# A change to a kernel

A Trainium2 kernel in raw Bass. Each change is traced through the code before it is run; then its result is given, and at the end why.

## The inputs

From the reference program:

~~~python
D_MODEL = 1024
BATCH = 1
SEQ = 256
DEPTH = 2
N_MIXERS = 2
SB_HEADS = 16
SB_HEAD_DIM = D_MODEL // SB_HEADS
Q_BLOCK = 128
RET_HEADS = 8
RET_QK_DIM = D_MODEL // RET_HEADS
RET_V_DIM = 2 * RET_QK_DIM
RET_CHUNK = 128
ROPE_BASE = 10000.0
N_EXPERTS = 16
N_GROUPS = 4
EXPERTS_PER_GROUP = N_EXPERTS // N_GROUPS
TOP_K = 2
D_EXPERT = D_MODEL // 2
N_SB = (DEPTH + 1) // 2
N_RET = DEPTH // 2
DEEPNORM_ALPHA = (2 * DEPTH) ** 0.25
DEEPNORM_BETA = (8 * DEPTH) ** -0.25
LN_EPS = 1e-5
DEPTH_2 = 1
SSM_WIDTH = D_MODEL // 2
SSM_GROUP = 16
SSM_GROUPS = SSM_WIDTH // SSM_GROUP
SSM_STATE = 64
DT_MIN = 1e-3
DT_MAX = 1e-1
ATTN_HEADS = 8
ATTN_KV_HEADS = 2
HEAD_DIM = 64
ATTN_WIDTH = ATTN_HEADS * HEAD_DIM
IDX_HEADS = 8
IDX_DIM = 32
TOPK_MAX = 256
ROPE_THETA = 10000.0
NEG_BIG = -1e30
PEER_HEADS = 8
PEER_KEYS = 128
PEER_EXPERTS = PEER_KEYS * PEER_KEYS
PEER_KEY_DIM = 128
PEER_TOPK = 16
PEER_CHUNK = 128
NORM_EPS = 1e-6
IN_WIDTH = sum(IN_SPLITS)
_drawn_inputs = setup_inputs
def setup_inputs(seed=0):
    out = dict(first_inputs(seed))
    for name, value in second_inputs(seed + 1).items():
        if name != "x":
            out[name + "_2"] = value
    return out
def setup_inputs(seed=0):
    import zlib
    import numpy as np
    out = dict(_drawn_inputs(seed))
    spreads = {}
    factors = {'ret_gn_g': 2.8,
     'a_re_2': 200.0,
     'norm_f_g_2': 22.945,
     'a_im_2': 30.376,
     'log_dt_2': 30.824,
     'b_re_2': 37.92,
     'b_im_2': 37.152,
     'c_re_2': 35.232,
     'c_im_2': 38.168}
    for name, (base, spread) in spreads.items():
        noise = np.random.default_rng([zlib.crc32(name.encode()), seed]).standard_normal(out[name].shape)
        drawn = base * np.exp(spread * noise) if base else spread * noise
        out[name] = __import__('jax').numpy.asarray(drawn.astype(out[name].dtype))
    for name, factor in factors.items():
        out[name] = (out[name] * factor).astype(out[name].dtype)
    return out
~~~

## The kernel

This version passes the check below. Parts that the changes do not touch are left out, as marked.

~~~python
from contextlib import ExitStack
import concourse.bass as bass
import numpy as np
from concourse import mybir
from concourse.alu_op_type import AluOpType as ALU
F32 = mybir.dt.float32
BF16 = mybir.dt.bfloat16
I32 = mybir.dt.int32
F32R = mybir.dt.float32r
U32 = mybir.dt.uint32
ACT = mybir.ActivationFunctionType
AX = mybir.AxisListType
P = 128
T = 256
# ... lines 15 to 24 left out
SB_HEADS = 16
SB_DIM = D // SB_HEADS
# ... lines 27 to 44 left out
MODS = 3 * KD
SPLIT_K = 2 * KD
FIRST_MODS = [(0, p) for p in range(MODS)] + [(1, p) for p in range(MODS)] + [(2, p) for p in range(SPLIT_K)]
LATER_MODS = [(2, p) for p in range(SPLIT_K, MODS)] + [(3, p) for p in range(MODS)]
# ... lines 49 to 53 left out
class Core:
    def __init__(self, nc, ctx, inputs):
# ... lines 56 to 59 left out
        self.bank = ctx.enter_context(nc.psum_tensor("bank", [P, 8, 512], F32))
        self.consts = self.sb("consts", [P, 7, P])
        self.ident = self.consts[:, 0, :]
        self.tri_neg = self.consts[:, 1, :]
        self.ones_neg = self.consts[:, 2, :]
# ... lines 65 to 75 left out
    def sb(self, name, shape, dt=F32):
        return self.ctx.enter_context(self.nc.sbuf_tensor(name, shape, dt))
# ... lines 78 to 96 left out
def fetch_chunks(sp, K, upto):
    upto = min(upto, CHUNKS)
    for n in range(K.fetched, upto):
        if n >= RING:
            sp.wait_ge(K.chunk_used, n - RING + 1)
        size = SHORT.get(n, CHUNK)
        sp.dma_start(K.ring[:, n % RING, 0:size], K.A["stream"][n, :, 0:size]).then_inc(K.landed[n % RING], 16)
    K.fetched = max(K.fetched, upto)
def wait_chunk(pe, K, n):
    pe.wait_ge(K.landed[n % RING], 16 * (n // RING + 1))
def feature_product(pe, K, n, xT, bank0, slot=None, land=None):
# ... lines 108 to 116 left out
def token_product(pe, K, n, xT, banks, cols=COLS, kt=KD, start=True, stop=True):
# ... lines 118 to 126 left out
    def __init__(self, K, scope, name, n0, x=None, x_done=False):
        split = lambda n, shape: scope.enter_context(K.nc.sbuf_tensor(f"{name}_{n}", [P] + shape, F32R))
        self.K, self.n0 = K, n0
# ... lines 130 to 205 left out
def first_buffers(K, scope):
    sb = lambda n, shape, dt=F32: scope.enter_context(K.nc.sbuf_tensor(n, shape, dt))
    K.hT = sb("hT", [P, KD, T])
    K.mod = sb("mod", [P, 3 * D])
    K.ring = sb("ring", [P, RING, CHUNK])
    K.c_row = sb("c_row", [P, D])
    K.mods, K.mod_bias = sb("mods", [P, 4, MODS]), sb("mod_bias", [P, 4, MODS])
    K.ln_cols, K.cols = sb("ln_cols", [P, 2, 4, KD]), sb("cols", [P, 2, KD])
    K.router, K.router_b = sb("router", [P, KD, EXPERTS]), sb("router_b", [P, EXPERTS])
def split_buffers(K, scope):
    K.halves = scope.enter_context(K.nc.sbuf_tensor("halves", [P, 2, KD * T], F32R))
    K.x_hi, K.x_lo = (K.halves[:, i, :].rearrange("p (k t) -> p k t", k=KD) for i in range(2))
class Modulations:
    def __init__(self, K, scope, name, blocks, slots):
        self.K, self.blocks, self.slots = K, blocks, slots
        self.ring = scope.enter_context(K.nc.sbuf_tensor(f"{name}_mod_ring", [P, slots, D], F32))
        self.junk = K.mod[:, D:2 * D].bitcast(BF16).rearrange("p (b k) -> p b k", b=2)
        self.landed = [K.sem(f"{name}_mod_in{i}") for i in range(slots)]
        self.used = K.sem(f"{name}_mod_used")
    def fetch(self, sp, first, last):
        for b in range(first, last):
            if b >= self.slots:
                sp.wait_ge(self.used, b - self.slots + 1)
            row, p = self.blocks[b]
            sp.dma_start(self.ring[:, b % self.slots, :], self.K.A["ada_t"][row, p]).then_inc(self.landed[b % self.slots], 16)
    def fold(self, dve, first, last):
        c_wide = self.K.bank[:, 6:8, :].rearrange("p b c -> p (b c)")
        for b in range(first, last):
            row, p = self.blocks[b]
            dve.wait_ge(self.landed[b % self.slots], 16 * (b // self.slots + 1))
            if b >= 2:
                dve.wait_ge(self.used, b - 1)
            dve.tensor_tensor_reduce(out=self.junk[:, b % 2, :], in0=self.ring[:, b % self.slots, :], in1=c_wide, scale=1.0, scalar=0.0,
                                     op0=ALU.mult, op1=ALU.add, accum_out=self.K.mods[:, row, p:p + 1]).then_inc(self.used, 1)
def norm_columns(dve, c, K, norm, row):
    c.do(dve.tensor_tensor(K.mods[:, row, 0:SPLIT_K], K.mods[:, row, 0:SPLIT_K], K.mod_bias[:, row, 0:SPLIT_K], ALU.add))
    shift, scale = (K.mods[:, row, i:SPLIT_K:2] for i in range(2))
# ... lines 243 to 245 left out
class GateRow:
    def __init__(self, K, name, row, banks):
        self.K, self.row, self.banks = K, row, banks
        self.column, self.diagonal, self.made, self.taken = (
            K.sem(f"{name}_gate_{s}") for s in ("column", "diagonal", "made", "taken"))
        self.diag = K.mod[:, 0:D].rearrange("p (k f) -> p k f", k=KD)
    def vector(self, dve):
        gate = self.K.mods[:, self.row, SPLIT_K:MODS]
        dve.tensor_tensor(gate, gate, self.K.mod_bias[:, self.row, SPLIT_K:MODS], ALU.add).then_inc(self.column, 1)
    def scalar_diagonal(self, act, ks=range(KD)):
        act.wait_ge(self.column, 1)
        for k in ks:
            gate = self.K.mods[:, self.row, SPLIT_K + k:SPLIT_K + k + 1]
            act.activation(self.diag[:, k, :], self.K.ident, ACT.Copy, scale=gate).then_inc(self.diagonal, 1)
    def tensor(self, pe):
        pe.wait_ge(self.diagonal, KD)
        for i in range(2):
            pe.matmul(self.K.bank[:, self.banks + i, :], self.K.ones_neg, self.diag[:, 4 * i:4 * i + 4, :], start=True,
# ... lines 264 to 291 left out
    def __init__(self, K, scope, name, s, split=False, last=False, by_half=False):
        self.K, self.s, self.split, self.last, self.by_half = K, s, split, last, by_half
# ... lines 294 to 311 left out
        K, mine = self.K, slice(tt * P, (tt + 1) * P)
# ... lines 313 to 327 left out
        K, c, s, cols = self.K, self.c, self.s, slice(half * 512, (half + 1) * 512)
# ... lines 329 to 336 left out
        K, c, s = self.K, self.c, self.s
# ... lines 338 to 344 left out
        K, c, mine = self.K, self.c, slice(tt * P, (tt + 1) * P)
# ... lines 346 to 358 left out
def stick_breaking_stage(K):
    nc = K.nc
    n0 = START["sb_in"]
    W = T + P
    act_done, dve_done, q_zeroed, zeroed = (K.sem(f"sb_{s}") for s in ("act_done", "dve_done", "q_zeroed", "v_zeroed"))
    with ExitStack() as stage:
        sb = lambda n, s: stage.enter_context(nc.sbuf_tensor(f"sb_{n}", s, F32))
        oT = sb("oT", [P, KD, T])
        mods = Modulations(K, stage, "sb", FIRST_MODS, 6)
        heads = stage.enter_context(ExitStack())
        sb = lambda n, s: heads.enter_context(nc.sbuf_tensor(f"sb_{n}", s, F32))
        qz = sb("qz", [P, SB_HEADS, T])
        kT = sb("kT", [P, KD, T])
# ... lines 372 to 378 stand in the diff
            c_in, small_in, c_wide, turned, cols_ready, h_raw, h_made, x_high, x_low, bias_ready, chain = (
                K.sem(f"ada_{s}") for s in ("c_in", "small_in", "c_wide", "turned", "cols", "h_raw", "h", "x_high", "x_low",
                                            "bias", "dve"))
            @block.sync
            def _(sp):
                sp.dma_start(K.c_row[:], K.A["c_row"].to_broadcast([P, D])).then_inc(c_in, 16)
                sp.dma_start(K.mod_bias[:], K.A["ada_b"]).then_inc(small_in, 16)
                fetch_chunks(sp, K, n0 + 1)
                mods.fetch(sp, 0, FIRST)
                fetch_chunks(sp, K, n0 + RING)
                for j in range(6):
                    mods.fetch(sp, FIRST + STEP * j, FIRST + STEP * (j + 1))
                    fetch_chunks(sp, K, n0 + j + 1 + RING)
                mods.fetch(sp, HEAD_MODS, HEAD_MODS + mods.slots)
            @block.gpsimd
            def _(pool):
                pool.memset(qz[:], 0.0).then_inc(q_zeroed, 1)
                pool.memset(vz[:], 0.0).then_inc(zeroed, 1)
                products.low(pool, n0, True)
                for k in range(KD):
                    pool.wait_ge(x_high, k + 1)
                    pool.tensor_tensor(K.x_lo[:, k, :], K.hT[:, k, :], K.x_hi[:, k, :].bitcast(F32), ALU.subtract).then_inc(x_low, 1)
                for j in range(1, 6):
                    products.low(pool, n0 + j, j < 4)
            @block.tensor
            def _(pe):
                pe.wait_ge(K.loaded, 32)
                for k in range(KD):
                    for tt in range(TT):
# ... lines 408 to 421 left out
                    if j < 4:
                        products.feature_product(pe, n0 + j, b)
                    else:
                        products.token_product(pe, n0 + j, [K.bank[:, b + tt, :] for tt in range(TT)])
            def empty(eng, i, done):
                def scaled(out, src, scale):
                    if i == 0:
                        return eng.activation(out, src, ACT.Copy, scale=scale)
                    return eng.tensor_scalar(out, src, scale, None, ALU.mult)
                eng.wait_ge(q_zeroed, 1)
                for j in range(6):
                    if i == 0 and j < 5:
# ... lines 434 to 440 stand in the diff
                        "p (c t) -> p c t", c=2)
                    eng.wait_ge(K.chunk_used, n0 + j + 1)
                    if 2 <= j < 4:
                        c = 4 * (j - 2) + 2 * i
                        scaled(kT[:, c:c + 2, :], src.rearrange("p (c t) -> p c t", c=2), 1.0).then_inc(done, 1)
                        continue
                    for half in range(2):
                        lo = half * SB_DIM
                        if j < 2:
                            head = 8 * j + 4 * i + half
                            last = scaled(qz[lo:lo + SB_DIM, head:head + 3:2, :],
                                          pair[lo:lo + SB_DIM, :, :], SB_DIM ** -0.5)
# ... lines 453 to 458 left out
            def _(act):
# ... lines 460 to 470 left out
                                   ACT.Copy).then_inc(h_raw, 1)
                products.high(act, n0, True)
                act.wait_ge(bias_ready, 1)
                for k in range(KD):
                    act.wait_ge(mods.used, 2 * k + 2)
                    for i in range(2):
                        one = K.mods[:, 0, 2 * k + i:2 * k + i + 1]
                        act.activation(one, one, ACT.Identity, bias=K.mod_bias[:, 0, 2 * k + i:2 * k + i + 1]).then_inc(cols_ready, 1)
                    act.wait_ge(cols_ready, 2 * k + 2)
                    act.wait_ge(h_raw, 4)
                    act.activation(K.hT[:, k, :], K.hT[:, k, :], ACT.Identity,
                                   bias=K.mods[:, 0, 2 * k:2 * k + 1], scale=K.mods[:, 0, 2 * k + 1:2 * k + 2]).then_inc(h_made, 1)
# ... lines 483 to 488 stand in the diff
                dve.wait_ge(small_in, 16)
                c.step(dve.tensor_scalar(K.mod_bias[:, :, 1:SPLIT_K:2], K.mod_bias[:, :, 1:SPLIT_K:2], 1.0, None, ALU.add))
                c.do(dve.tensor_scalar(K.mod_bias[:, :, SPLIT_K:MODS], K.mod_bias[:, :, SPLIT_K:MODS], 1.0, None, ALU.add))
                dve.sem_inc(bias_ready, 1)
                dve.wait_ge(c_wide, 1)
                mods.fold(dve, 0, FIRST)
                empty(dve, 1, dve_done)
        z_made, z_abs, soft, sp_made, sp_masked, s_made, a_made, a_masked, o_made, o_done = (
            K.sem(f"sb_{s}") for s in ("z_made", "z_abs", "soft", "sp_made", "sp_masked", "s_made", "a_made",
                                       "a_masked", "o_made", "o_done"))
        act_chain = K.sem("sb_act")
# ... lines 500 to 507 stand in the diff
            def _(sp):
# ... lines 509 to 536 stand in the diff
                        if h % 2 == 0 and pair >= 2:
                            pe.wait_ge(o_done, pair - 1)
                        pe.wait_ge(a_masked, h + 1)
                        parts = [(out, vz[:, 0, h, :], a[:, 0:T]), (out[:, P:T], vz[:, 1, h, :], a[:, T:W])]
                        for n, (o, v, prob) in enumerate(parts if h % 2 == 0 else parts[::-1]):
                            last = pe.matmul(o, v, prob, start=(h % 2 == 0 and n == 0), stop=(h % 2 == 1 and n == 1),
                                             skip_group_check=True)
# ... lines 544 to 551 stand in the diff
                        if h >= NB:
# ... lines 553 to 567 stand in the diff
                        act.wait_ge(z_abs, i + 1)
                        if i >= NB:
                            act.wait_ge(sp_made, i - NB + 1)
# ... lines 571 to 593 stand in the diff
        with ExitStack() as scope, nc.Block() as block:
            s = scope.enter_context(nc.sbuf_tensor("sb_norm_s", [P, TT, D], F32))
            norm = LayerNorm(K, scope, "sb", s)
            gate = GateRow(K, "sb", 0, 4)
            chain = K.sem("sb_out_dve")
            @block.sync
            def _(sp):
                mods.fetch(sp, REST + mods.slots, len(FIRST_MODS))
                fetch_chunks(sp, K, next_start("sb_out") + RING)
            @block.tensor
            def _(pe):
                def product(tt, dh):
                    wait_chunk(pe, K, n_out + dh)
# ... lines 607 to 624 left out
                router_logits(pe, K, norm, 1)
            @block.scalar
            def _(act):
                gate.scalar_diagonal(act)
                gate.scalar_take(act)
                for tt in range(TT):
                    norm.scalar_std(act, tt)
                    norm.scalar_take(act, tt)
            @block.vector
            def _(dve):
                c = Chain(dve, chain)
                dve.wait_ge(mods.used, REST)
                dve.wait_ge(K.small_loaded, 48)
# ... lines 638 to 651 stand in the diff
                norm.vector_var(dve, 1)
                norm.vector_norm(dve, 1)
                norm.vector_take(dve, 1)
def moe_stage(K, layer):
    nc = K.nc
    name = f"moe{layer}"
    n0, n_end = START[name], next_start(name)
    s_ = lambda s: K.sem(f"{name}_{s}")
    exp_ready, exp_made, group_ready, ranks_made, weights_ready, flag_ready = (
        s_(s) for s in ("exp_ready", "exp_made", "group", "ranks", "weights", "flag"))
    silu_done, prod_done, hidden_done, chain, spread, copied = (
        s_(s) for s in ("silu", "prod", "hidden", "dve", "spread", "copied"))
    with ExitStack() as stage:
# ... lines 665 to 1022 left out
        def tensor_dense(pe):
# ... lines 1024 to 1040 left out
            for n in range(EXPERTS // 2):
                if n >= 4:
                    pe.wait_ge(copied, n - 3)
                pe.matmul(K.bank[:, n % 4, :], K.ones_neg, diag[:, 2 * n:2 * n + 2, :], start=True,
# ... lines 1045 to 1116 left out
        with nc.Block() as block:
# ... lines 1118 to 1144 left out
            def _(pe):
# ... lines 1146 to 1152 left out
                pe.matmul(K.bank[:, 1, 0:GROUPS], K.tri_neg, group[:, 0, :], start=True, stop=False)
                pe.matmul(K.bank[:, 1, 0:GROUPS], K.ones_neg, group[:, 1, :], start=False, stop=True)
                pe.matmul(K.bank[:, 2, 0:GROUPS], K.tri_neg, group[:, 1, :], start=True, stop=True)
                pe.matmul(K.bank[:, 3, 0:GROUPS], K.ones_neg, group[:, 0, :], start=True, stop=False)
                pe.matmul(K.bank[:, 3, 0:GROUPS], K.ones_neg, group[:, 1, :], start=False, stop=True).then_inc(ranks_made, 1)
# ... lines 1158 to 1173 left out
            def _(act):
# ... lines 1175 to 1178 left out
                act.activation(gated_s[:, 0:1], K.ident[:, 0:1], ACT.Exp)
                act.wait_ge(exp_ready, 1)
                act.activation(ex[:], pr[:], ACT.Exp).then_inc(exp_made, 1)
# ... lines 1182 to 1185 left out
                act.activation(col[:, 5, :], col[:, 4, :], ACT.Exp).then_inc(exp_made, 1)
# ... lines 1187 to 1261 left out
def retention_stage(K):
# ... lines 1263 to 1268 left out
    s_made, decayed, o_made, o_copied, gn_in, centred = (
        s_(s) for s in ("s_made", "decayed", "o_made", "o_copied", "gn_in", "centred"))
    var_ready, std_ready, out_ready, turned, x_high, x_low, rows_in = (
        s_(s) for s in ("var", "std", "out", "turned", "x_high", "x_low", "rows_in"))
    with ExitStack() as stage:
# ... lines 1274 to 1284 left out
        mods = Modulations(K, stage, "ret", LATER_MODS, 3)
# ... lines 1286 to 1296 left out
        W = T + P
        FOLDS = {j: (3 * (j - FROM), min(3 * (j - FROM + 1), len(LATER_MODS))) for j in range(FROM, CH)}
        s_b = scr[:, :, 0:W]
# ... lines 1300 to 1305 left out
        with nc.Block() as block:
            @block.sync
            def _(sp):
# ... lines 1309 to 1312 left out
                for j in range(CH):
                    if j + 1 in FOLDS:
                        mods.fetch(sp, *FOLDS[j + 1])
# ... lines 1316 to 1324 left out
            def _(pe):
                def swap(n):
                    pe.wait_ge(act_done if n % 2 == 0 else dve_done, n // 2 + 1)
                    if n >= 2:
                        pe.wait_ge(rotated, n - 1)
                    pe.matmul(K.bank[:, 6 + n % 2, :], K.swap128, qkT[:, 2 * n:2 * n + 2, :], start=True,
                              stop=True).then_inc(swapped, 1)
                def scores(h):
                    pe.wait_ge(rotated, 5 + h // 2)
                    if h >= 1:
                        pe.wait_ge(decayed, h)
                    qT, kT = qkT[:, h, :], qkT[:, KD + h, :]
                    pe.matmul(K.bank[:, 4, 0:T], kT[:, 0:P], qT, start=True, stop=True)
                    pe.matmul(K.bank[:, 4, T:W], kT[:, P:T], qT[:, P:T], start=True, stop=True).then_inc(s_made, 1)
                def values(h):
# ... lines 1340 to 1347 left out
                    pe.matmul(K.bank[:, 5, RET_V:], s[:, T:W], v[:, h, 1, :], start=False, stop=True).then_inc(o_made, 1)
# ... lines 1349 to 1360 left out
                for j in range(4):
# ... lines 1362 to 1365 left out
                    if j >= 1:
                        swap(2 * (j - 1))
                        swap(2 * (j - 1) + 1)
                for j in range(4, 12):
# ... lines 1370 to 1372 left out
                    for i, h in enumerate(heads_of(j)):
                        scores(h)
# ... lines 1375 to 1381 left out
                    if j == 4:
                        swap(6)
                        swap(7)
# ... lines 1385 to 1461 left out
            def _(dve):
# ... lines 1463 to 1468 left out
                def rotate(n):
                    x = qkT[:, 2 * n:2 * n + 2, :]
                    two = lambda r: trig[:, r, :].unsqueeze(1).to_broadcast([P, 2, T])
                    s2 = scr[:, n % 2, :].rearrange("p (c t) -> p c t", c=2)
                    dve.wait_ge(swapped, n + 1)
                    c.step(dve.tensor_tensor(s2, K.bank[:, 6 + n % 2, :].rearrange("p (c t) -> p c t", c=2), two(1), ALU.mult))
                    c.do(dve.tensor_tensor(x, x, two(0), ALU.mult))
                    dve.tensor_tensor(x, x, s2, ALU.add).then_inc(rotated, 1)
                def fade(h):
                    dve.wait_ge(s_made, h + 1)
# ... lines 1479 to 1482 left out
                    dve.tensor_tensor(s[:, T:W], K.bank[:, 4, T:W], decay[:, h, 0:P], ALU.mult).then_inc(decayed, 1)
# ... lines 1484 to 1522 left out
                for j in range(CH):
# ... lines 1524 to 1529 left out
                    folds = [(b, b + 1) for b in range(*FOLDS.get(j, (0, 0)))]
                    if heads_of(j):
                        first, second = heads_of(j)
                        fade(first)
                        mods.fold(dve, *folds[0])
                        fade(second)
                        moments(first)
                        mods.fold(dve, *folds[1])
                        moments(second)
                        mods.fold(dve, *folds[2])
                        centre((first, second))
                    else:
                        if pair_of(j) is not None:
                            open_pair(pair_of(j))
                        for b in folds:
                            mods.fold(dve, *b)
# ... lines 1546 to 1561 left out
                    if 1 <= j <= 4:
                        rotate(2 * (j - 1))
                        rotate(2 * (j - 1) + 1)
                dve.wait_ge(mods.used, len(LATER_MODS))
# ... lines 1566 to 1576 left out
def rms_norm_turn_stage(K, name, gain, before=None, load=None, room=None, out=None):
# ... lines 1578 to 1627 left out
class Second:
    def __init__(self, K, scope, scan):
        self.K = K
        NT = S5_TILES
# ... lines 1632 to 1641 left out
        self.par, self.col = sb("s5_par", [P, 3, NT]), sb("s5_col", [P, 16, NT])
        self.c_in, self.c_parts = sb("s5_c_in", [P, 2, NT, 16]), sb("s5_c_parts", [P, 4, NT, 16])
        self.d_skip = sb("s5_d_skip", [P, 4])
        self.steps, self.quarter = sb("s5_steps", [P, T]), sb("s5_quarter", [P, 1])
        self.first_tables = sb("s5_tables_a", [P, NT * T])
        self.top, self.mx, self.total = sb("dsa_top", [P, 8]), sb("dsa_mx", [P, 2, 2]), sb("dsa_total", [P, 2, 2])
        self.ss, self.eps = sb("norm2_ss", [P, 2 * TT]), sb("norm2_eps", [P, 1])
        self.bz, self.cz = sb("s5_bz", [P, 2, NT, P], scan), sb("s5_cz", [P, 2, NT, P], scan)
        self.par_in, self.c_loaded, self.rope_in = (K.sem(f"second_{n}") for n in ("par_in", "c_in", "rope_in"))
        self.b_in = [K.sem(f"second_b_in{i}") for i in range(4)]
        self.rope = K.c_row[:].rearrange("p (a b t) -> p a b t", a=2, b=2)
    def more_tables(self, scope):
        self.last_tables = scope.enter_context(self.K.nc.sbuf_tensor("s5_tables_b", [P, S5_TILES * T], F32))
    def load(self, sp):
        A = self.K.A
        for i, n in enumerate(("a_re", "a_im", "log_dt")):
            sp.dma_start(self.par[:, i, :], A[n]).then_inc(self.par_in, 16)
        for j in range(0, S5_TILES, 4):
            sp.dma_start(self.bz[:, :, j:j + 4, :], A["b_channel"][:, :, j:j + 4, :]).then_inc(self.b_in[j // 4], 16)
            if j == 0:
                for i, n in enumerate(("c_re", "c_im")):
                    sp.dma_start(self.c_in[:, i, :, :], A[n]).then_inc(self.c_loaded, 16)
        sp.dma_start(self.rope[:, 0, :, :], A["rope64"]).then_inc(self.rope_in, 16)
        sp.dma_start(self.rope[:, 1, :, :], A["rope32"]).then_inc(self.rope_in, 16)
        sp.dma_start(self.d_skip[:], A["d_skip"]).then_inc(self.rope_in, 16)
def gate_halves(j):
    return range(3 * (j - 8) // 2, 3 * (j - 7) // 2)
def second_mixer_stage(K, S, queries):
    nc = K.nc
    NT = S5_TILES
    n_in, n_gates, n_glu, n_last, n_ssm, n_attn, n_out = (
        START[n] for n in ("in2", "gates", "w_glu", "last_gate", "ssm_up", "attn_up", "w_out2"))
    s_ = lambda s: K.sem(f"mix_{s}")
    unit_made, unit_taken, short_made, swapped, rotated, zeroed, chain = (
        s_(s) for s in ("unit_made", "unit_taken", "short_made", "swapped", "rotated", "zeroed", "dve"))
    angle_ready, angle_done, coef_ready, steps_ready, pool_chain, c_ready = (
        s_(s) for s in ("angle_ready", "angle_done", "coef", "steps", "pool", "c_ready"))
    abs_made = s_("abs")
    turns_made, frac_made, tab_done, bu_made, bu_used, s_ready, y_made, y_taken = (
        s_(s) for s in ("turns", "frac", "tab", "bu_made", "bu_used", "states", "y_made", "y_taken"))
    group_made, group_taken, gelu_done, sig_done, y_ready, gates_open, ssm_made, ssm_taken = (
        s_(s) for s in ("group_made", "group_taken", "gelu", "sig", "y_ready", "gates_open", "ssm_made", "ssm_taken"))
    idx_made, relu_done, score_ready, score_masked, pick_ready, pick_masked = (
# ... lines 1685 to 1692 left out
    tab_parts = [part[:].rearrange("p (j i t) -> p j i t", j=NT // 2, i=2) for part in (S.first_tables, S.last_tables)]
# ... lines 1694 to 1705 left out
    kT = S.yaT[:, 0:2, :]
    C = lambda i: S.col[:, i, :]
    units = [(tt, j) for tt in range(TT) for j in range(4)]
    pair = lambda n: [S.qT[:, 0:2, :], S.qT[:, 2:4, :], kT, S.qiT[:]][n]
    halves = lambda a: a.rearrange("p (c t) -> p c t", c=2)
    own = lambda tt: slice(tt * P, (tt + 1) * P)
    with nc.Block() as block:
# ... lines 1713 to 1720 left out
        def _(pool):
# ... lines 1722 to 1729 left out
            wide = lambda i: C(i).unsqueeze(2).to_broadcast([P, NT, 16])
# ... lines 1731 to 1754 left out
        def _(pe):
            def unit(i):
                n, q = n_in + i // 4, i % 4
                if q == 0:
                    wait_chunk(pe, K, n)
                if i >= 4:
                    pe.wait_ge(unit_taken, i - 3)
                w = K.ring[:, n % RING, :].rearrange("p (k c) -> p k c", k=KD)
                for k in range(KD):
                    last = pe.matmul(K.bank[:, UNIT_BANKS[q], 0:T], w[:, k, q * P:(q + 1) * P], K.hT[:, k, :],
                                     start=(k == 0), stop=(k == KD - 1))
                last.then_inc(K.chunk_used if q == 3 else unit_made, 1)
# ... lines 1767 to 1789 left out
            def swap(n):
                pe.wait_ge(unit_taken, (6, 8, 12, 12)[n])
                if n >= 1:
                    pe.wait_ge(rotated, n)
                out = K.bank[:, 5, :]
                if n == 2:
                    pe.matmul(out[:, 0:T], K.swap64, kT[:, 0, :], start=True, stop=True)
                    pe.matmul(out[:, T:], K.swap32, kT[:, 1, :], start=True, stop=True).then_inc(swapped, 1)
                else:
                    pe.matmul(out, K.swap32 if n == 3 else K.swap64, pair(n), start=True, stop=True).then_inc(swapped, 1)
# ... lines 1800 to 1826 left out
                    pe.wait_ge(relu_done, n - 1)
                for r in range(2):
                    h = first + r
                    last = pe.matmul(K.bank[:, n % 2, r * T:r * T + (tt + 1) * P], S.qiT[:, h // 4, own(tt)],
                                     S.kiz[:, h % 4, 0:(tt + 1) * P], start=True, stop=True)
                last.then_inc(idx_made, 1)
            for i in range(4):
                unit(i)
            inputs_of(0)
            unit(4)
            for j in range(NT):
                if j >= 1:
                    outputs_of(j - 1)
                if j + 1 < NT:
                    inputs_of(j + 1)
                if j in (3, 4):
                    swap(j - 3)
                if j in (8, 9):
                    swap(j - 6)
                if j < 7:
                    unit(5 + j)
                if j == 7:
                    short(0)
                    short(1)
                if j >= 8:
                    for h in gate_halves(j):
                        gate_half(h // 2, n_gates + h // 4, h % 2)
                if j >= 12:
                    index(2 * (j - 12))
                    index(2 * (j - 12) + 1)
            outputs_of(NT - 1)
            def logits(n):
                tt, j = units[n]
                if n < 2:
                    pe.wait_ge(bu_used, NT)
                else:
                    pe.wait_ge(l_used, n - 1)
                for h in range(2):
                    last = pe.matmul(K.bank[:, 2 + n % 2, h * T:h * T + (tt + 1) * P], S.qT[:, j, own(tt)],
                                     S.kz[:, h, 0:(tt + 1) * P], start=True, stop=True)
# ... lines 1867 to 1977 left out
        def _(act):
# ... lines 1979 to 1989 left out
            def take_unit(i):
# ... lines 1991 to 1995 left out
                to = (S.uT[:, q, :] if n == 0 else S.qT[:, q, :] if n == 1 else
                      (kT[:, 0, :], S.qiT[:, 0, :], S.qiT[:, 1, :], kT[:, 1, :])[q])
# ... lines 1998 to 2027 left out
            act.activation(C(0), S.par[:, 2, :], ACT.Exp).then_inc(angle_done, 1)
            act.wait_ge(angle_ready, 1)
            act.activation(C(2), C(1), ACT.Exp).then_inc(angle_done, 1)
# ... lines 2031 to 2037 left out
            take_unit(2)
            take_unit(3)
            turns(4, 8)
            tables(1)
            take_unit(4)
            turns(8, 16)
            tables(2)
            take_unit(5)
            tables(3)
            take_unit(6)
            tables(4)
            for i in range(7, 12):
                take_unit(i)
            take_short(0)
            take_short(1)
            for j in range(8, NT):
                for h in gate_halves(j):
                    if h % 2:
                        take_gate(h // 2, n_gates + h // 4, h // 4, ACT.Copy)
                if j >= 12:
                    relu(2 * (j - 12))
                    relu(2 * (j - 12) + 1)
            act.wait_ge(y_taken, 4)
            act.activation(S.yT[:], S.yT[:], ACT.Gelu_apprx_tanh).then_inc(gelu_done, 1)
            act.wait_ge(group_made, 4)
            act.activation(sig[:, 0:2, :], halves(K.bank[:, 6, :]), ACT.Sigmoid).then_inc(group_taken, 1)
            act.wait_ge(K.chunk_used, n_glu + 1)
            act.activation(sig[:, 2:4, :], halves(K.bank[:, 7, :]), ACT.Sigmoid).then_inc(group_taken, 1)
            act.wait_ge(group_taken, 8)
            act.sem_inc(sig_done, 1)
            act.activation(gates[:, 0, :, :], gates[:, 0, :, :], ACT.Sigmoid).then_inc(gates_open, 1)
            act.activation(gates[:, 1, :, 0:COLS], gates[:, 1, :, 0:COLS], ACT.Sigmoid).then_inc(gates_open, 1)
            def exponentials(n):
# ... lines 2071 to 2073 left out
                for h in range(2):
                    last = act.activation(lg[:, n % 2, h, 0:w], lg[:, n % 2, h, 0:w], ACT.Exp, bias=S.mx[:, n % 2, h:h + 1],
# ... lines 2076 to 2127 left out
        def _(dve):
# ... lines 2129 to 2193 left out
            def rotate(n):
                x, s2 = pair(n), scr[:, 1, :, :]
                which = S.rope[:, 1 if n == 3 else 0, :, :]
                two = lambda r: which[:, r, :].unsqueeze(1).to_broadcast([P, 2, T])
                if n == 2:
                    two = lambda r: S.rope[:, :, r, :]
                dve.wait_ge(S.rope_in, 48)
                dve.wait_ge(swapped, n + 1)
                c.step(dve.tensor_tensor(s2, halves(K.bank[:, 5, :]), two(1), ALU.mult))
                c.do(dve.tensor_tensor(x, x, two(0), ALU.mult))
                if n != 2:
                    dve.tensor_tensor(x, x, s2, ALU.add).then_inc(rotated, 1)
                    dve.wait_ge(rotated, n + 1)
                    return
                dve.wait_ge(zeroed, 3)
                for h in range(2):
                    r = slice(64 * h, 64 * h + 64)
                    c.step(dve.tensor_tensor(S.kz[r, h, :], kT[r, 0, :], s2[r, 0, :], ALU.add))
                for h in range(4):
                    r = slice(32 * h, 32 * h + 32)
                    last = dve.tensor_tensor(S.kiz[r, h, :], kT[r, 1, :], s2[r, 1, :], ALU.add)
                    if h < 3:
                        c.step(last)
                last.then_inc(rotated, 1)
                c.settle()
                dve.wait_ge(rotated, n + 1)
# ... lines 2220 to 2239 left out
                c.do(dve.match_replace(work[:, 0:w], S.top[:], src, TAKEN))
            def picked(tt):
                w = (tt + 1) * P
                c.do(dve.tensor_scalar(work[:, 0:w], work[:, 0:w], 0.5 * TAKEN, -NEG, ALU.is_lt, ALU.mult))
                dve.tensor_scalar(bias[:, tt, 0:w], work[:, 0:w], NEG, None, ALU.add).then_inc(pick_ready, 1)
                dve.wait_ge(pick_ready, tt + 1)
            angles()
            fractions(0)
            coefficients()
            fractions(1)
            for j in range(NT):
                tile(j)
                if j % 4 == 0 and j:
                    take(j // 4 - 1)
                if j < 3:
                    fractions(j + 2)
                if j in (4, 5):
                    rotate(j - 4)
                if j in (9, 10):
                    rotate(j - 7)
                if j >= 13:
                    weigh(2 * (j - 13))
                    weigh(2 * (j - 13) + 1)
            take(3)
            weigh(6)
            weigh(7)
            for r in range(SEL // 8):
                pick_round(0, r)
            picked(0)
            dve.wait_ge(gelu_done, 1)
            dve.wait_ge(sig_done, 1)
            dve.tensor_tensor(S.yT[:], S.yT[:], sig, ALU.mult).then_inc(y_ready, 1)
            def scores(n):
                tt, j = units[n]
                w = (tt + 1) * P
                if j == 0:
                    dve.wait_ge(pick_masked, tt + 1)
                dve.wait_ge(l_made, n + 1)
                if n >= 2:
                    dve.wait_ge(p_turned, n - 1)
                x = lg[:, n % 2, :, 0:w]
                dve.scalar_tensor_tensor(x, K.bank[:, 2 + n % 2, :].rearrange("p (h s) -> p h s", h=2)[:, :, 0:w], 0.125,
                                         bias[:, tt, 0:w].unsqueeze(1).to_broadcast([P, 2, w]), ALU.mult,
                                         ALU.add).then_inc(l_used, 1)
                dve.wait_ge(l_used, n + 1)
                c.do(dve.tensor_reduce(S.mx[:, n % 2, :], x, AX.X, ALU.max))
                dve.tensor_scalar(S.mx[:, n % 2, :], S.mx[:, n % 2, :], -1.0, None, ALU.mult).then_inc(max_ready, 1)
# ... lines 2287 to 2306 left out
            for i in range(len(units) + 2):
                if i < len(units):
                    scores(i)
# ... lines 2310 to 2379 left out
class ValueRoom:
    def __init__(self, K):
        self.K = K
    def row(self, scope, name, dt, width=D, side="right"):
        return scope.enter_context(self.K.nc.sbuf_tensor(f"peer_{name}", [P, width], dt, side=side))
# ... lines 2385 to 2394 left out
class ExpertKeys:
# ... lines 2396 to 2422 left out
    def fetch(self, sp, n):
        sp.dma_start(self.u[:, n % U_SLOTS, :, :], self.K_A["peer_u"][n]).then_inc(self.u_in[n % U_SLOTS], 16)
# ... lines 2425 to 2435 left out
def peer_query_stage(K, S, products, scores, first):
    nc = K.nc
    n_wq, n_keys = START["peer_wq"], START["peer_keys"]
    act_done, dve_done, s_made = (K.sem(f"peerq_{s}") for s in ("act_done", "dve_done", "s_made"))
    with ExitStack() as stage, nc.Block() as block:
        qT = S.first_tables[:].rearrange("p (h t) -> p h t", t=T)
        @block.sync
        def _(sp):
            fetch_chunks(sp, K, CHUNKS)
            sp.wait_ge(products.used, 4 * products.Q)
            for n in range(U_SLOTS):
                first.fetch(sp, n)
        @block.tensor
        def _(pe):
# ... lines 2450 to 2453 left out
            for n in range(8):
# ... lines 2455 to 2462 left out
                last.then_inc(s_made, 1)
# ... lines 2464 to 2470 left out
        def _(act):
# ... lines 2472 to 2476 left out
            for n in range(0, 8, 2):
                act.wait_ge(s_made, n + 1)
                act.activation(scores[:, n // 4, n % 4 * 512:(n % 4 + 1) * 512], K.bank[:, n, :], ACT.Copy)
            first.first_high(act)
        @block.vector
        def _(dve):
# ... lines 2483 to 2485 left out
            for n in range(1, 8, 2):
                dve.wait_ge(s_made, n + 1)
                dve.tensor_copy(scores[:, n // 4, n % 4 * 512:(n % 4 + 1) * 512], K.bank[:, n, :])
# ... lines 2489 to 2494 left out
def peer_stage(K, first, scores, scores_scope, h_hi, h_lo, h_scope, over, stage, route, out):
# ... lines 2496 to 2509 left out
    v = [scores[:, 0, 1024:2048], scores[:, 1, 1024:2048], u_slot[1]]
# ... lines 2511 to 2519 left out
    a_hot, b_hot = (scores[:, i, 0:2 * QT * P].rearrange("p (b q i) -> p b q i", b=2, q=QT) for i in range(2))
# ... lines 2521 to 2535 left out
    with nc.Block() as block:
# ... lines 2537 to 2566 left out
        def _(pe):
# ... lines 2568 to 2580 left out
            def unit(m, b):
                pe.wait_ge(a_ready, m + 1)
                pe.wait_ge(b_ready, m + 1)
                pe.wait_ge(g_used, m + 1)
                for q in range(QT):
                    last = pe.matmul(K.bank[:, 3 + b, q * P:(q + 1) * P], a_hot[:, b, q, :], b_hot[:, b, q, :],
                                     start=True, stop=True)
                last.then_inc(g_made, 1)
# ... lines 2589 to 2594 left out
            with pe.Fori(0, EARLY // (2 * U_SLOTS)) as g:
                for r in range(2 * U_SLOTS):
                    n = g * (2 * U_SLOTS) + (EARLY + r)
                    tile(n, r % U_SLOTS, taken, g * (2 * U_SLOTS) + (r + 1))
                    unit(g * (2 * U_SLOTS) + r, r % 2)
            for r in range(EARLY // (2 * U_SLOTS) * 2 * U_SLOTS, PK - EARLY):
                tile(EARLY + r, r % U_SLOTS, taken, r + 1)
                if r < UNITS:
                    unit(r, r % 2)
# ... lines 2604 to 2640 left out
        def _(act):
# ... lines 2642 to 2657 left out
            for tt in range(TT):
                act.wait_ge(exp_ready, tt + 1)
                act.activation(sel[:, 2, tt, :], sel[:, 2, tt, :], ACT.Exp).then_inc(exp_done, 1)
# ... lines 2661 to 2697 left out
        def _(dve):
# ... lines 2699 to 2701 left out
            for tt in range(TT):
                for h in range(PK_HEADS):
                    for half in range(2):
                        m = 2 * h + half
                        top_sixteen(dve, c, val[:, half, :], idx[:, half, :], scores[:, tt, m * PK:(m + 1) * PK])
# ... lines 2707 to 2811 left out
def program(nc, inputs, out):
    with ExitStack() as ctx:
        K = Core(nc, ctx, inputs)
        with ExitStack() as scope:
# ... lines 2816 to 2828 left out
            with ExitStack() as second:
# ... lines 2830 to 2836 left out
                scores = scores_scope.enter_context(nc.sbuf_tensor("peer_scores", [P, TT, 2048], F32, side="right"))
        with ExitStack() as peer, ExitStack() as route:
            keys = ExpertKeys(K, peer, route)
            peer_query_stage(K, S, queries, scores, keys)
            K.recycle_sems()
            peer_stage(K, keys, scores, scores_scope, h_hi, h_lo, h_scope, over, peer, route, out)
# ... lines 2843 to 2880 left out
    before = np.exp((n + 1.0 + P - 1.0 - m) * lg)
# ... lines 2882 to 2955 left out
~~~

## The check

Each version is built for the chip and then run in the instruction-level simulator with its race detector on. The run must end, and the outputs must be finite and agree with the reference within bounds. A version can fail by a data race, a semaphore race, a deadlock, NaN or inf, wrong values, a read of memory that it has not written, or a refusal by the build. The simulator fills memory that was never written with NaN and refuses most reads of bytes that still belong to an earlier tile.

## Change 1, to the kernel above

~~~diff
--- before.py
+++ after.py
@@ -372,7 +372,7 @@
         vz = sb("vz", [P, TT, SB_HEADS, P])
         STEP, FIRST = 3, SPLIT_K
         HEAD_MODS = FIRST + 6 * STEP
-        REST = HEAD_MODS + 2 + SB_HEADS
+        REST = HEAD_MODS + SB_HEADS
         FIRST_BANKS = (0, 1, 4, 5)
         with ExitStack() as scope, nc.Block() as block:
             products = SplitProducts(K, scope, "sb_in", n0, (K.x_hi, K.x_lo), True)
@@ -434,7 +434,7 @@
                         products.high(eng, n0 + j + 1, j + 1 < 4)
                     if j == 4:
                         eng.wait_ge(zeroed, 1)
-                    if i == 1:
+                    if i == 1 and j < 5:
                         mods.fold(eng, FIRST + STEP * j, FIRST + STEP * (j + 1))
                     src = K.bank[:, 2 * j % 6 + i, :]
                     pair = K.bank[:, FIRST_BANKS[2 * i]:FIRST_BANKS[2 * i] + 2, 0:T] if j == 0 else src.rearrange(
@@ -483,6 +483,7 @@
                     act.wait_ge(h_made, k + 1)
                     act.activation(K.x_hi[:, k, :], K.hT[:, k, :], ACT.Copy).then_inc(x_high, 1)
                 empty(act, 0, act_done)
+                act.preload_act_table_set("natural_log_exp_and_others")
             @block.vector
             def _(dve):
                 c = Chain(dve, chain)
@@ -500,8 +501,7 @@
         with nc.Block() as block:
             NB = 3
             zabs, soft_b, sp_b, a_b = (sb(n, [P, NB, W]) for n in ("zabs", "softb", "spb", "ab"))
-            zbank = lambda h: K.bank[:, h % 2, 0:W]
-            sbank = lambda h: K.bank[:, 2 + h % 2, 0:W]
+            zbank = lambda h: K.bank[:, h % 4, 0:W]
             def diagonal(buf):
                 return buf.rearrange("p (b q) -> p b q", q=P)[:, 0:3:2, :]
             @block.sync
@@ -509,28 +509,22 @@
                 mods.fetch(sp, HEAD_MODS + mods.slots, REST + mods.slots)
             @block.tensor
             def _(pe):
-                def scores(h, out, tile, stop):
-                    if tile == 0:
-                        return pe.matmul(out[:, 0:T], kT[:, h // 2, 0:P], qz[:, h, :], start=True, stop=stop)
-                    return pe.matmul(out[:, T:W], kT[:, h // 2, P:T], qz[:, h, P:T], start=True, stop=stop)
-                for i in range(SB_HEADS + 3):
+                for i in range(SB_HEADS + 4):
                     if i < SB_HEADS:
-                        if i >= 2:
-                            pe.wait_ge(sp_made, i - 1)
-                        scores(i, zbank(i), 0, True)
-                        scores(i, zbank(i), 1, True).then_inc(z_made, 1)
-                    h = i - 1
+                        if i >= 4:
+                            pe.wait_ge(a_made, i - 3)
+                        z = zbank(i)
+                        pe.matmul(z[:, 0:T], kT[:, i // 2, 0:P], qz[:, i, :], start=True, stop=True)
+                        pe.matmul(z[:, T:W], kT[:, i // 2, P:T], qz[:, i, P:T], start=True, stop=True).then_inc(z_made, 1)
+                    h = i - 2
                     if 0 <= h < SB_HEADS:
-                        if h >= 2:
-                            pe.wait_ge(a_made, h - 1)
-                        scores(h, sbank(h), 0, False)
                         pe.wait_ge(sp_masked, h + 1)
-                        sp = sp_b[:, h % NB, :]
-                        pe.matmul(sbank(h)[:, P:T], K.ones_neg, sp[:, T:W], start=False, stop=False)
-                        pe.matmul(sbank(h)[:, 0:T], K.tri_neg, sp[:, 0:T], start=False, stop=True)
-                        scores(h, sbank(h), 1, False)
-                        pe.matmul(sbank(h)[:, T:W], K.tri_neg, sp[:, T:W], start=False, stop=True).then_inc(s_made, 1)
-                    h = i - 3
+                        sp, z = sp_b[:, h % NB, :], zbank(h)
+                        pe.matmul(z[:, P:T], K.ones_neg, sp[:, T:W], start=False, stop=False, skip_group_check=True)
+                        pe.matmul(z[:, 0:T], K.tri_neg, sp[:, 0:T], start=False, stop=True, skip_group_check=True)
+                        pe.matmul(z[:, T:W], K.tri_neg, sp[:, T:W], start=False, stop=True,
+                                  skip_group_check=True).then_inc(s_made, 1)
+                    h = i - 4
                     if h >= 0:
                         pair, a = h // 2, a_b[:, h % NB, :]
                         out = K.bank[:, 4 + pair % 2, 0:T]
@@ -544,8 +538,8 @@
                         last.then_inc(o_made, 1)
             @block.vector
             def _(dve):
-                mods.fold(dve, HEAD_MODS, HEAD_MODS + 2)
-                for i in range(SB_HEADS + 4):
+                mods.fold(dve, FIRST + 5 * STEP, HEAD_MODS)
+                for i in range(SB_HEADS + 5):
                     h = i - 1
                     if 0 <= h < SB_HEADS:
                         dve.wait_ge(soft, 2 * h + 2)
@@ -553,15 +547,14 @@
                             dve.wait_ge(s_made, h - NB + 1)
                         dve.scalar_tensor_tensor(sp_b[:, h % NB, :], zbank(h), 0.0, soft_b[:, h % NB, :], ALU.max,
                                                  ALU.add).then_inc(sp_made, 1)
-                        mods.fold(dve, HEAD_MODS + 2 + h, HEAD_MODS + 3 + h)
-                    h = i - 4
+                        mods.fold(dve, HEAD_MODS + h, HEAD_MODS + 1 + h)
+                    h = i - 5
                     if h >= 0 and h % 2 == 1:
                         dve.wait_ge(o_made, h + 1)
                         dve.tensor_copy(oT[:, h // 2, :], K.bank[:, 4 + h // 2 % 2, 0:T]).then_inc(o_done, 1)
             @block.scalar
             def _(act):
-                act.preload_act_table_set("natural_log_exp_and_others")
-                for i in range(SB_HEADS + 1):
+                for i in range(SB_HEADS + 2):
                     if i < SB_HEADS:
                         act.wait_ge(z_made, i + 1)
                         act.activation(zabs[:, i % NB, :], zbank(i), ACT.Abs).then_inc(z_abs, 1)
@@ -571,23 +564,23 @@
                         act.activation(zabs[:, i % NB, :], zabs[:, i % NB, :], ACT.Exp, scale=-1.0).then_inc(soft, 1)
                         act.wait_ge(soft, 2 * i + 1)
                         act.activation(soft_b[:, i % NB, :], zabs[:, i % NB, :], ACT.Ln, bias=1.0).then_inc(soft, 1)
-                    h = i - 1
+                    h = i - 2
                     if h >= 0:
                         act.wait_ge(s_made, h + 1)
                         if h >= NB:
                             act.wait_ge(o_made, h - NB + 1)
-                        act.activation(a_b[:, h % NB, :], sbank(h), ACT.Exp).then_inc(a_made, 1)
+                        act.activation(a_b[:, h % NB, :], zbank(h), ACT.Exp).then_inc(a_made, 1)
             @block.gpsimd
             def _(pool):
                 mask = dict(compare_op=ALU.is_gt, fill=0.0, base=0, pattern=[[0, 2], [1, P]], channel_multiplier=-1)
-                for i in range(SB_HEADS + 1):
+                for i in range(SB_HEADS + 2):
                     if i < SB_HEADS:
                         pool.wait_ge(sp_made, i + 1)
                         d = diagonal(sp_b[:, i % NB, :])
                         pool.affine_select(out=d, in_=d, **mask).then_inc(sp_masked, 1)
-                    if i >= 1:
-                        pool.wait_ge(a_made, i)
-                        d = diagonal(a_b[:, (i - 1) % NB, :])
+                    if i >= 2:
+                        pool.wait_ge(a_made, i - 1)
+                        d = diagonal(a_b[:, (i - 2) % NB, :])
                         pool.affine_select(out=d, in_=d, **mask).then_inc(a_masked, 1)
         heads.close()
         n_out = START["sb_out"]
@@ -638,14 +631,14 @@
                 gate.vector(dve)
                 norm_columns(dve, c, K, 0, 1)
                 norm.start(dve)
-                mods.fold(dve, REST, REST + 5)
+                mods.fold(dve, REST, REST + 6)
                 dve.wait_ge(gate.taken, 2)
                 norm.vector_half(dve, 0, 0, 0)
-                mods.fold(dve, REST + 5, REST + 8)
+                mods.fold(dve, REST + 6, REST + 9)
                 norm.vector_half(dve, 1, 0, 1)
                 norm.vector_var(dve, 0)
                 norm.vector_norm(dve, 0)
-                mods.fold(dve, REST + 8, len(FIRST_MODS))
+                mods.fold(dve, REST + 9, len(FIRST_MODS))
                 norm.vector_half(dve, 2, 1, 0)
                 norm.vector_take(dve, 0)
                 norm.vector_half(dve, 3, 1, 1)
~~~

### Trace

1. The hunks in order.
 - `REST` drops from HEAD_MODS+18 to HEAD_MODS+16.
 - In `empty`, the fold for j=5 is removed (`if i == 1 and j < 5`).
 - `preload_act_table_set` moves to the end of the first block's scalar program.
 - `sbank` is removed and `zbank` becomes `h % 4`, banks 0 to 3.
 - The PE loop runs 20 trips. z is written once per head and accumulated into in place, `z_made`/`s_made` mark the two phases, and bank reuse waits on `a_made`.
 - The DVE opens the second block with folds FIRST+15 to HEAD_MODS, then one fold per head; its output copy lags by 5.
 - ACT `a_b` and its Pool mask lag by 2.
 - The third block's folds are re-split at REST+6 and REST+9.

2. Constants. D=1024 is fixed by D_MODEL, and its division by P gives KD=8. So MODS=24, SPLIT_K=16 and len(FIRST_MODS)=24+24+16=64. FIRST=16, STEP=3, HEAD_MODS=16+18=34. REST was 34+2+16=52 and is now 50. The modulation ring has 6 slots.

3. Fold coverage. First block: `mods.fold(dve, 0, FIRST)` gives 0..15, and j=0..4 gives 16..30. Second block: 31..33, then 34+h for h=0..15, ending with 49. Third block: 50..55, 56..58, 59..63. Every block is folded once, in order, so no sum is lost. Final count is 64.

4. Is each fetch satisfied inside its own block? `fetch` does `sp.wait_ge(self.used, b - self.slots + 1)`, so b needs used ≥ b-5. The first block's sync program is untouched. It fetches 0..15, then three per j up to 33, then `mods.fetch(sp, HEAD_MODS, HEAD_MODS + mods.slots)`, that is 34..39. Needed values: b=33 needs 28, b=34 needs 29, b=36 needs 31, b=37 needs 32, b=39 needs 34.

5. What raises `used` in the first block? Only `fold` does, once per b. The DVE program there is `mods.fold(dve, 0, FIRST)` followed by `empty(dve, 1, dve_done)`. Trips j=0..4 add 15 to 16, giving 31. At j=5 the condition is false. The first block's maximum is 31, so SP passes b=36 and stops at b=37 for 32. The old code reached 34 here, exactly what b=39 needs.

6. Can folds 31..33 in the second block release that wait? They can only if the DVE may enter it while SP is still in the first. The printed code leans on a join between blocks. The second block's PE writes banks 1 and 2 (`zbank`) in trips 1 and 2, with no wait on `act_done` or `dve_done`, though DVE reads bank 1 at j=3 and ACT reads bank 2 at j=4 of the first block. So the block exit joins the engines, SP included. SP never arrives, the DVE waits at the join, and folds 31..33 are never issued. This is a cycle: SP needs fold 31, the fold needs the join, the join needs SP.

7. Could SP's own order be relieved by chunk fetches? `fetch_chunks` precedes the last `mods.fetch`, and its waits are on `chunk_used`, raised by PE. Nothing there raises `used`. The stop at b=37 holds on every schedule.

8. The other fetches, for comparison. Second block: b=40..55, last need 50, and folds reach 50 inside the block. Third block: b=56..63, last need 58, and folds reach 64. Those close; only the first block is short, by three.

9. PSUM accumulation in the second block. Each head writes `z[:, 0:T]` with start=True and then `z[:, T:W]` with start=True in the same bank. W=384 fp32 is 1536 bytes, within one 2 KiB bank. The Trainium skill on PSUM states that a first_mm matmul clears the written bits of the whole bank over the quadrants it writes. For head 0 in bank 0, the second matmul clears the bits of columns 0..255 and sets 256..383. Later `pe.matmul(z[:, P:T], K.ones_neg, ..., start=False)` finds clear bits at 128..255 and overwrites the score. Then `tri_neg` on 0:T overwrites columns 0..127 and adds to the suffix value in 128..255. The query-key score is missing from 0:T, and `a_b` becomes the exponential of the suffix sum alone. The old code finished 0:T before the start=True on tile 1. This is a second fault: finite, wrong values, `skip_group_check` notwithstanding.

10. Bank reuse and ordering. Trip i=4 rewrites bank 0 after `a_made` ≥ 1, following the Exp of head 0; i=15 rewrites bank 3 after `a_made` ≥ 12, head 11. PE writes into z for h wait for `sp_masked` h+1, which follows `sp_made`, which follows the DVE read; that read waited on `soft` 2h+2, after ACT's Abs. The accumulation races no reader.

11. Buffer and loop waits. `a_b` slot h%3 waits on `o_made` h-2, posted at PE trip h+1; that trip needs `a_made` only to h-2. `sp_b` for h waits on `s_made` h-2, posted at trip h-1. The last head, 15, has s at trip 17, its a at ACT trip 17, o at PE trip 19, and the DVE copy at trip 20, the last. No cycle arises there. The copied banks 4 and 5 and fold input banks 6 and 7 stay clear of 0..3.

12. Table preload. It now follows `empty(act, 0, ...)`, after the first block's activations, and supplies the set with exp and ln. No order problem is found.

13. Weighing. The first-block wait for 32 against a maximum of 31 is certain and precedes every matmul of the second block, so the lost accumulation of step 9 would not be reached. The forecast is a hang at the end of the first block, with wrong values next in line were the block exit not to join SP.

Verdict before the run: it deadlocks (chance of passing: 2 in 100).

### Result

The version deadlocked.

~~~text
DeadlockException: Deadlock detected!
simulate(): machine quiescent with 5 timeline(s) still parked — deadlock:
  Core 0: SP waits for DVE, DVE waits for PL, PL waits for SP.
  The program has branches, so an instruction said to be still to come may never run.
  Core 0: SP is stuck at I-138 (DMACopy, kernel.py:230): sb_mod_used (Sem117) is 31 and must be >= 32. DVE I-15625 (ISA, kernel.py:238) would add 1, but comes 4 instructions after I-1038, where DVE is stuck; 32 more instructions would add to it.
  Core 0: DVE is stuck at I-1038 (EventSemaphore, just before kernel.py:238): barrier_Pool_Activation_PE_DVE_SP_release (Sem97) is 0 and must be >= 1. PL I-1043 (EventSemaphore, just before kernel.py:580) would add 4, but comes 1 instruction after I-1042, where PL is stuck; 11 more instructions would add to it.
  Core 0: PL is stuck at I-1042 (EventSemaphore, just before kernel.py:580): barrier_Pool_Activation_PE_DVE_SP_gather (Sem96) is 3 and must be >= 4. SP I-1039 (Drain, just before kernel.py:230) would add 1, but comes 4 instructions after I-138, where SP is stuck; 44 more instructions would add to it.
  Core 0: PE is stuck at I-1036 (EventSemaphore, just before kernel.py:517): barrier_Pool_Activation_PE_DVE_SP_release (Sem97) is 0 and must be >= 1. PL I-1043 (EventSemaphore, just before kernel.py:580) would add 4, but comes 1 instruction after I-1042, where PL is stuck; 11 more instructions would add to it.
  ... the rest is left out
~~~

## Trying a fix

Steps 5 and 6: SP, I-138, has `sb_mod_used` 31 and needs 32, while DVE waits at barrier I-1038. First-block fetches must stop at block 36 and the second block resume at 37, keeping the moved fold. Step 9's lost scores also need one `start=True` per bank.

~~~diff
--- before.py
+++ after.py
@@ -390,5 +390,5 @@
                     mods.fetch(sp, FIRST + STEP * j, FIRST + STEP * (j + 1))
                     fetch_chunks(sp, K, n0 + j + 1 + RING)
-                mods.fetch(sp, HEAD_MODS, HEAD_MODS + mods.slots)
+                mods.fetch(sp, HEAD_MODS, FIRST + 5 * STEP + mods.slots)
             @block.gpsimd
             def _(pool):
@@ -507,5 +507,5 @@
             @block.sync
             def _(sp):
-                mods.fetch(sp, HEAD_MODS + mods.slots, REST + mods.slots)
+                mods.fetch(sp, FIRST + 5 * STEP + mods.slots, REST + mods.slots)
             @block.tensor
             def _(pe):
@@ -516,5 +516,6 @@
                         z = zbank(i)
                         pe.matmul(z[:, 0:T], kT[:, i // 2, 0:P], qz[:, i, :], start=True, stop=True)
-                        pe.matmul(z[:, T:W], kT[:, i // 2, P:T], qz[:, i, P:T], start=True, stop=True).then_inc(z_made, 1)
+                        pe.matmul(z[:, T:W], kT[:, i // 2, P:T], qz[:, i, P:T], start=False, stop=True,
+                                  skip_group_check=True).then_inc(z_made, 1)
                     h = i - 2
                     if 0 <= h < SB_HEADS:
~~~

The last first-block fetch, 36, needs 31 uses, exactly what the DVE supplies; fetch 37 waits for fold 31 at the start of the second block. The first score matmul clears the whole bank's bits, so the second overwrites 256..383 and keeps the bits of 0..255 for the sums. The new risk is stale data there if the clear covered less than the bank. Left-out lines and the moved preload remain smaller risks. Chance of passing: 88 in 100.

The patched version passed the check.

The pass confirms that both blocks complete with correct values; the patched version was not run on a chip. The patch cures the hang, giving up the first-block prefetch of 37..39. "First-block fetches must stop at block 36" is too strong: 36 is the latest end, and an earlier one would serve, with the second block resuming there. The `start=False` hunk was not tested alone, so step 9's fault is not proven by a run.

## Why change 1 failed

A wait ahead of a block's exit that joins the engines can count only increments issued before that exit. This follows from the wait in `fetch` and the barrier in the message. Before the change the block made 34 folds, exactly what b=39 needs. A chip would hang too: the Trainium skill on debugging hangs names unsatisfiable semaphore waits as a cause of kernel hangs.

The trace in hindsight. The forecast of a hang was right. Steps 4 and 5 decided it. Step 6 inferred the join between blocks from unguarded bank writes; the message's barrier semaphores settle it. Step 7 leaned partly on left-out lines for what raises `chunk_used`; the message puts SP on `sb_mod_used`.

Step 9's second fault was not run, since the hang comes first. It follows from the zero-region rule in the Trainium skill on PSUM. The patched version does not have it: its `z[:, T:W]` matmul uses `start=False`, so the bits of columns 0..255 stay set and the clear bits at 256..383 make it overwrite.

To carry over. When increments of a semaphore move past a block barrier, recount the highest value reachable before the barrier against every wait left ahead of it, including a prefetch whose lines the change does not touch. When an accumulation moves into a bank written in two parts, check that the second part's start flag does not clear the first part's written bits while matmuls have still to add to that part.
